# A change to a kernel

A Trainium2 kernel in Tile for eight cores. Each change is traced through the code before it is run; then its result is given, and at the end why.

## The inputs

From the reference program:

~~~python
D_MODEL = 1024
BATCH = 1
SEQ = 1024
DEPTH = 1
PLE_DIM = 256
ATTN_HEADS = 8
ATTN_KV_HEADS = 2
ATTN_HEAD_DIM = 64
ATTN_GROUPS = ATTN_HEADS // ATTN_KV_HEADS
WINDOW = 128
ATTN_BLOCK = 128
ROPE_THETA = 10000.0
DN_HEADS = 4
DN_HEAD_DIM = 128
DN_CONV = 4
DN_CHUNK = 64
D_FF = 4 * D_MODEL
EPS = 1e-6
ATTN_Q = ATTN_HEADS * ATTN_HEAD_DIM
ATTN_KV = ATTN_KV_HEADS * ATTN_HEAD_DIM
DN_W = DN_HEADS * DN_HEAD_DIM
MIX_WIDTH = ATTN_Q + DN_W
SPLIT_SIZES = (ATTN_Q, ATTN_KV, ATTN_KV, DN_W, DN_W, DN_W, DN_W, DN_HEADS, DN_HEADS)
D_IN = sum(SPLIT_SIZES)
CONV_CH = 3 * DN_W
kernel_name = "hybrid_swa_sink_gated_deltanet_block"
_drawn_inputs = setup_float32
def setup_float32(seed: int = 0) -> dict:
    key = jax.random.key(0)
    ks = jax.random.split(key, 20)
    f32 = jnp.float32
    nrm = lambda k, shape, s: jax.random.normal(k, shape, f32) * s
    gain = lambda k, shape: 1.0 + 0.02 * jax.random.normal(k, shape, f32)
    dt = jnp.exp(jax.random.uniform(ks[6], (DEPTH, DN_HEADS), f32, np.log(1e-3), np.log(1e-1)))
    return {
        "x": nrm(ks[0], (BATCH, SEQ, D_MODEL), 1.0),
        "p": nrm(ks[1], (DEPTH, BATCH, SEQ, PLE_DIM), 1.0),
        "norm_mix": gain(ks[2], (DEPTH, D_MODEL)),
        "w_in": nrm(ks[3], (DEPTH, D_MODEL, D_IN), D_MODEL ** -0.5),
        "conv_w": nrm(ks[4], (DEPTH, DN_CONV, CONV_CH), DN_CONV ** -0.5),
        "a_log": jnp.log(jax.random.uniform(ks[5], (DEPTH, DN_HEADS), f32, 1.0, 16.0)),
        "dt_bias": dt + jnp.log(-jnp.expm1(-dt)),
        "dn_norm": gain(ks[7], (DEPTH, DN_HEAD_DIM)),
        "sinks": nrm(ks[8], (DEPTH, ATTN_HEADS), 0.5),
        "w_o": nrm(ks[9], (DEPTH, MIX_WIDTH, D_MODEL), MIX_WIDTH ** -0.5),
        "norm_mlp": gain(ks[10], (DEPTH, D_MODEL)),
        "w_up": nrm(ks[11], (DEPTH, D_MODEL, D_FF), D_MODEL ** -0.5),
        "w_down": nrm(ks[12], (DEPTH, D_FF, D_MODEL), D_FF ** -0.5),
        "norm_ple": gain(ks[13], (DEPTH, D_MODEL)),
        "w_ple_gate": nrm(ks[14], (DEPTH, D_MODEL, D_MODEL), D_MODEL ** -0.5),
        "w_ple_proj": nrm(ks[15], (DEPTH, PLE_DIM, D_MODEL), PLE_DIM ** -0.5),
        "norm_final": gain(ks[16], (D_MODEL,)),
    }
def setup_float32(seed=0):
    import zlib
    import numpy as np
    out = dict(_drawn_inputs(seed))
    spreads = {}
    factors = {'norm_mix': 4.063,
     'dn_norm': 6.792,
     'sinks': 200.0,
     'norm_mlp': 11.824,
     'norm_ple': 200.0,
     'norm_final': 23.547,
     'p': 8.0,
     'w_ple_gate': 8.0,
     'w_ple_proj': 8.0}
    for name, (base, spread) in spreads.items():
        noise = np.random.default_rng([zlib.crc32(name.encode()), seed]).standard_normal(out[name].shape)
        drawn = base * np.exp(spread * noise) if base else spread * noise
        out[name] = __import__('jax').numpy.asarray(drawn.astype(out[name].dtype))
    for name, factor in factors.items():
        out[name] = (out[name] * factor).astype(out[name].dtype)
    return out
def setup_inputs():
    return {k: jnp.asarray(v).astype(jnp.bfloat16) for k, v in setup_float32(0).items()}
~~~

## The kernel

This version passes the check below. Parts that the changes do not touch are left out, as marked.

~~~python
import numpy as np
import ml_dtypes
from concourse import mybir, bass
from concourse.replica_groups import get_hbm_peer
BF = mybir.dt.bfloat16
F32 = mybir.dt.float32
ALU = mybir.AluOpType
ACTF = mybir.ActivationFunctionType
AX = mybir.AxisListType
EPS = 1e-6
def input_shard_spec():
    return {
        "p": (None, None, ("core_a", "core_b", "hbm"), None),
        "w_up": (None, None, "hbm"),
        "w_down": (None, "hbm", None),
    }
def _const_tables():
    r = np.arange(128)
    ident = np.eye(128)
    R = np.zeros((128, 128))
    for c in range(128):
        if c % 64 < 32:
# ... lines 23 to 27 left out
    for lev in range(7):
        n = 1 << lev
        M = ((r[:, None] // n) % 2 == 1) & (r[None, :] // n == r[:, None] // n - 1)
# ... lines 31 to 45 left out
def kernel(tc, ins, outs):
    nc = tc.nc
    out = outs[0]
    GROUPS = [list(range(8))]
# ... lines 50 to 54 left out
    with contextlib.ExitStack() as es:
        pool = es.enter_context(tc.sbuf_pool(name="main", bufs=1))
        wp = es.enter_context(tc.sbuf_pool(name="wstream", bufs=9))
        ps = es.enter_context(tc.psum_pool(name="ps", bufs=1))
        def sb(shape, dt, name, tag=None, bufs=None):
            if tag is None:
                return pool.tile(shape, dt, name=name)
            return pool.tile(shape, dt, name=name, tag=tag, bufs=bufs)
        def fA(name, n=512):
            return sb([128, n], F32, name, tag="fA", bufs=4)
        def fS(name, n=512):
            return sb([128, n], F32, name, tag="fS", bufs=3)
        def b1k(shape, name):
            return sb(shape, BF, name, tag="b1k", bufs=3)
        def bank(name, dt=F32, tag="A", bufs=None):
            bufs = {"A": 3, "B": 2, "S": 3}[tag]
            n = 512 if dt == F32 else 1024
            return ps.tile([128, n], dt, name=name, tag=tag, bufs=bufs)
        def flat(t):
            return t[:].rearrange("p h c -> p (h c)")
        x_d = ins["x"]
        w_in = ins["w_in"]
        V_, A_, P_, T_ = nc.vector, nc.scalar, nc.gpsimd, nc.tensor
        def wtile(name):
            return wp.tile([128, 8, 512], BF, name=name, tag="w")
# ... lines 80 to 87 left out
        for i in range(8):
            T_.matmul(pwarm[:], lhsT=Xl[0][:, 0, :], rhs=flat(Xl[0]), start=True, stop=True)
        com = sb([128, 11 * 128], BF, "com")
        A_.dma_start(out=com[:, 0:128], in_=common_d[:, 0:128])
        A_.dma_start(out=rows[0:8, :], in_=ins["norm_mix"][0, :].rearrange("(k p) -> k p", p=128))
        A_.dma_start(out=rows[8:56, :], in_=ins["conv_w"][0, :, :].rearrange("j (t p) -> (j t) p", p=128))
        dnb = sb([128, 1], BF, "dnb")
        P_.dma_start(out=dnb[:], in_=ins["dn_norm"][0, :].unsqueeze(1))
        sm = sb([128, 16], BF, "sm")
        A_.dma_start(out=com[:, 128:384], in_=common_d[:, 128:384])
        P_.dma_start(out=sm[:, 0:4], in_=ins["a_log"][0:1, :].broadcast_to([128, 4]))
        P_.dma_start(out=sm[:, 4:8], in_=ins["dt_bias"][0:1, :].broadcast_to([128, 4]))
        P_.dma_start(out=sm[:, 8:16], in_=ins["sinks"][0:1, :].broadcast_to([128, 8]))
        A_.preload_act_table_set("natural_log_exp_and_others")
        pid = nc.sync.partition_id()
        prev = (pid + 7) % 8
        x2 = sb([128, 2, 1024], BF, "x2")
        nc.sync.dma_start(out=x2[:, 1, :], in_=x_d[0, bass.ds(pid * 128, 128), :])
        nc.sync.dma_start(out=x2[:, 0, :], in_=x_d[0, bass.ds(prev * 128, 128), :])
        per = sb([128, 129], BF, "per")
        def wload(dst, lo, n, eng=nc.sync):
            eng.dma_start(out=dst, in_=w_in[0, :, lo : lo + n].rearrange("(k p) c -> p k c", p=128))
        wba = sb([128, 8, 8], BF, "wba")
        wk, wq, wv, wa, wkv, wz = [wtile(n) for n in ("wk", "wq", "wv", "wa", "wkv", "wz")]
        wload(wk[:, :, 0:256], 1280, 256)
        nc.sync.dma_start(out=per[:], in_=per_d[bass.ds(pid * 128, 128), :])
# ... lines 114 to 120 left out
        cs = sb([128, 2, 96], F32, "cs")
        nc.sync.dma_start(out=cs[:].rearrange("p b c -> p (b c)"), in_=cs_d[bass.ds(pid * 128, 128), :])
        wload(wz[:], 2304, 512)
        w_o = ins["w_o"]
        wo = []
        for i in range(2):
            t = wp.tile([128, 4, 1024], BF, name=f"wo{i}", tag="w")
            nc.sync.dma_start(out=t[:], in_=w_o[0, 512 * i : 512 * i + 512, :].rearrange("(t p) c -> p t c", p=128))
            wo.append(t)
        ident = com[:, 0:128]
        Rt = com[:, 128:256]
        triub = com[:, 256:384]
        ownm = com[:, 10 * 128 : 11 * 128]
        def lvl(l):
            return com[:, (3 + l) * 128 : (4 + l) * 128]
        ones = sb([128, 1], BF, "ones")
        V_.memset(ones[:], 1.0)
        onesf = sb([128, 128], F32, "onesf")
        V_.memset(onesf[:], 1.0)
        epst = sb([128, 1], F32, "epst")
        V_.memset(epst[:], EPS)
        nhalf = sb([128, 8], F32, "nhalf")
        V_.memset(nhalf[:], -0.5)
        LT = sb([128, 4, 128], BF, "LT", tag="tOn", bufs=8)
        On = [sb([128, 4, 128], BF, f"On{l}", tag="tOn", bufs=8) for l in range(7)]
        for l in range(2, 7):
            V_.memset(On[l][:], 0.0)
        pr = bank("rowsT", BF)
        T_.transpose(pr[:, 0:128], rows[:], ident)
        par = sb([128, 64], F32, "par")
        V_.tensor_copy(out=par[:], in_=pr[:, 0:64])
        gmix = par[:, 0:8]
        dnw = sb([128, 1], F32, "dnw")
        diag = sb([128, 48, 128], BF, "diag", tag="big12", bufs=1)
        def mkdiag(eng, base, tiles=range(4), after=None):
            for t in tiles:
                for j in range(4):
                  i = j * 12 + base + t
                  with tc.issue_after(after.ins) if after is not None else contextlib.nullcontext():
                    i_dg = eng.tensor_scalar(out=diag[:, i, :], in0=ident, scalar1=par[:, 8 + i : 9 + i], scalar2=0.5, op0=ALU.mult, op1=ALU.mult)
            return i_dg
        i_dgk = mkdiag(P_, 4)
        with tc.issue_after(i_dgk.ins):
            P_.tensor_copy(out=dnw[:], in_=dnb[:])
        uT = sb([128, 8, 256], BF, "uT", tag="u4", bufs=1)
        for i in range(2):
            xp = bank(f"xp1{i}", BF, tag="S")
            for k in range(4):
                T_.transpose(xp[:, k * 128 : (k + 1) * 128], x2[:, 1, (4 * i + k) * 128 : (4 * i + k + 1) * 128], ident)
            i_uto = V_.tensor_tensor(out=uT[:, 4 * i : 4 * i + 4, 128:256], in0=xp[:, 0:512].rearrange("p (k c) -> p k c", k=4),
                                     in1=gmix[:, 4 * i : 4 * i + 4].unsqueeze(2).broadcast_to([128, 4, 128]), op=ALU.mult)
        xp0 = bank("xp0", BF, tag="S")
        for k in range(8):
            T_.transpose(xp0[:, k * 128 : (k + 1) * 128], x2[:, 0, k * 128 : (k + 1) * 128], ident)
        with tc.issue_after(i_uto.ins):
            i_utp = V_.tensor_tensor(out=uT[:, :, 125:128], in0=xp0[:].rearrange("p (k c) -> p k c", k=8)[:, :, 125:128],
                                     in1=gmix.unsqueeze(2).broadcast_to([128, 8, 3]), op=ALU.mult)
        ssx = sb([128, 2], F32, "ssx")
        for blk in (1, 0):
            xsq = b1k([128, 1024], f"xsq{blk}")
            A_.activation(out=xsq[:], in_=x2[:, blk, :], func=ACTF.Square, scale=1.0 / 32, accum_out=ssx[:, blk : blk + 1])
        lnr = sb([128, 2], F32, "lnr")
        A_.activation(out=lnr[:], in_=ssx[:], func=ACTF.Ln, bias=epst[:])
        rs2 = sb([128, 2], F32, "rs2")
        i_rs2 = A_.activation(out=rs2[:], in_=lnr[:], func=ACTF.Exp, scale=-0.5)
        for k in range(6):
            with tc.issue_after(i_rs2.ins):
                i_u0c = A_.mul(out=uT[:, k, 0:125], in_=xp0[:, k * 128 : k * 128 + 125], mul=gmix[:, k : k + 1])
        flag = sb([128, 1], F32, "flag")
        with tc.issue_after(i_utp.ins):
            i_flag = V_.tensor_copy(out=flag[:], in_=per[:, 128:129])
        dgr = fA("dgr", 256)
        with tc.issue_after(i_flag.ins):
            V_.tensor_scalar(out=dgr[:, 0:128], in0=ident, scalar1=rs2[:, 0:1], scalar2=flag[:], op0=ALU.mult, op1=ALU.mult)
            i_dgr = V_.tensor_scalar(out=dgr[:, 128:256], in0=ident, scalar1=rs2[:, 1:2], scalar2=None, op0=ALU.mult)
        def dnproj_mm(nm, w, half, tag="B"):
            pp = bank(f"pp{nm}{half}", tag=tag)
            for tt in range(2):
                t = half * 2 + tt
                for k in range(8):
                    i_mm = T_.matmul(pp[:, tt * 131 : tt * 131 + 131], lhsT=w[:, k, t * 128 : (t + 1) * 128], rhs=uT[:, k, 125:256], start=k == 0, stop=k == 7)
            return pp, i_mm
        def dnproj_ev(xin, half, pp):
            return V_.tensor_tensor(out=xin[:, half * 2 : half * 2 + 2, 0:131], in0=pp[:, 0:262].rearrange("p (t c) -> p t c", t=2), in1=rb, op=ALU.mult)
        def dnproj(nm, w, after):
            xin = sb([128, 4, 132], BF, f"cin_{nm}")
            for half in range(2):
                with tc.issue_after(after.ins):
                    pp, i_mm = dnproj_mm(nm, w, half)
                dnproj_ev(xin, half, pp)
            return xin, i_mm
# ... lines 212 to 225 left out
        V_.tensor_copy(out=triuf[:], in_=triub)
# ... lines 227 to 234 left out
        A_.activation(out=ea[:], in_=sm[:, 0:4], func=ACTF.Exp)
        e1 = sb([128, 4], F32, "e1")
        A_.activation(out=e1[:], in_=ab[:], func=ACTF.Exp)
# ... lines 238 to 240 left out
        V_.scalar_tensor_tensor(out=spl[:], in0=ad[:], scalar=0.0, in1=l1[:], op0=ALU.max, op1=ALU.add)
        gt = sb([128, 4], F32, "gt")
        V_.scalar_tensor_tensor(out=gt[:], in0=spl[:], scalar=-1.0, in1=ea[:], op0=ALU.mult, op1=ALU.mult)
        rhalf = sb([128, 1], F32, "rhalf")
        V_.tensor_scalar(out=rhalf[:], in0=rown, scalar1=0.5, scalar2=None, op0=ALU.mult)
# ... lines 246 to 248 left out
        V_.tensor_scalar(out=beta[:], in0=beta[:], scalar1=0.5, scalar2=0.5, op0=ALU.mult, op1=ALU.add)
        gbx = sb([128, 4, 128], F32, "gbx", tag="fA", bufs=4)
        i_gbx = V_.tensor_copy(out=gbx[:], in_=gt[:].unsqueeze(2).broadcast_to([128, 4, 128]))
        def dnconv(nm, xin, base, tag="B"):
            a = sb([128, 4, 128], BF, f"act_{nm}")
            for half in range(2):
                pc = bank(f"pc{nm}{half}", tag=tag)
                for tt in range(2):
                    t = half * 2 + tt
                    for j in range(4):
                        i_pc = T_.matmul(pc[:, tt * 128 : (tt + 1) * 128], lhsT=diag[:, j * 12 + base + t, :], rhs=xin[:, t, j : j + 128], start=j == 0, stop=j == 3)
                th = fA(f"th_{nm}{half}", 256)
                with tc.issue_after(i_ln.ins):
                    A_.activation(out=th[:], in_=pc[:, 0:256], func=ACTF.Tanh)
                V_.scalar_tensor_tensor(out=flat(a)[:, half * 256 : half * 256 + 256], in0=th[:], scalar=1.0, in1=pc[:, 0:256], op0=ALU.add, op1=ALU.mult)
            return a, i_pc
# ... lines 265 to 272 left out
        V_.tensor_scalar(out=ngt[:], in0=pG[:, 0:4], scalar1=-1.0, scalar2=None, op0=ALU.mult)
        def sumsq(t, nm, after=None, after_a=None):
            p = bank(f"pss{nm}", tag="B")
            s2 = sb([128, 4, 128], BF, f"s2_{nm}", tag="s2", bufs=1)
            for half in range(2):
                sl = slice(half * 256, half * 256 + 256)
                with tc.issue_after(after_a.ins) if after_a is not None else contextlib.nullcontext():
                  i_s2 = A_.activation(out=flat(s2)[:, sl], in_=flat(t)[:, sl], func=ACTF.Square)
            for h in range(4):
              with tc.issue_after(after.ins) if after is not None else contextlib.nullcontext():
                T_.matmul(p[:, h : h + 1], lhsT=s2[:, h, :], rhs=ones[:], start=True, stop=True)
            se = sb([128, 4], F32, f"se_{nm}")
            V_.tensor_scalar(out=se[:], in0=p[:, 0:4], scalar1=EPS, scalar2=None, op0=ALU.add)
            return se, i_s2
# ... lines 287 to 291 left out
        D = sb([128, 4, 128], F32, "D", tag="f2", bufs=2)
# ... lines 293 to 300 left out
        V_.tensor_copy(out=glast[:], in_=pD[:].rearrange("p (h i) -> p h i", h=4)[:, :, 127])
        eG = sb([128, 4], F32, "eG")
        A_.activation(out=eG[:], in_=ngt[:], func=ACTF.Exp, scale=-1.0)
        dl = sb([128, 4], F32, "dl")
        A_.activation(out=dl[:], in_=glast[:], func=ACTF.Exp)
        kdl = sb([128, 4], F32, "kdl")
        V_.tensor_tensor(out=kdl[:], in0=glast[:], in1=ngt[:], op=ALU.add)
        A_.activation(out=kdl[:], in_=kdl[:], func=ACTF.Exp)
        r2 = sb([128, 4], F32, "r2")
        V_.reciprocal(out=r2[:], in_=se[:])
        rb2 = sb([128, 4], F32, "rb2")
        V_.tensor_tensor(out=rb2[:], in0=r2[:], in1=beta[:], op=ALU.mult)
        V = [sb([128, 2, 128], BF, f"V{c}") for c in range(2)]
        T = [sb([128, 2, 128], BF, f"T{c}") for c in range(2)]
# ... lines 315 to 344 left out
        for l in range(1, 7):
            n = 1 << l
            def blocks(ap, odd):
                return ap.rearrange("p (g two n) -> p g two n", two=2, n=n)[:, :, odd, :]
            for c in range(2):
                X = Xl[l - 1][:, 2 * c : 2 * c + 2, :]
# ... lines 351 to 373 left out
        mkdiag(V_, 8, after=i_gbx)
        mkdiag(V_, 0, after=i_gbx)
        rr = sb([128, 4], F32, "rr")
        P_.tensor_tensor(out=rr[:], in0=se[:], in1=nhalf[:, 0:4], op=ALU.pow)
# ... lines 378 to 383 left out
        def bc(t):
            return t[:, 0:4].unsqueeze(2).broadcast_to([128, 4, 128])
        def h4(p):
            return p[:, 0:512].rearrange("p (h c) -> p h c", h=4)
        pkt = bank("pkt", BF, tag="B")
        for h in range(4):
            T_.transpose(pkt[:, h * 128 : (h + 1) * 128], kT[:, h, :], ident)
        ktok = sb([128, 4, 128], BF, "ktok")
        A_.copy(out=flat(ktok), in_=pkt[:, 0:512])
        kg = sb([128, 4, 128], BF, "kg")
        for h in range(4):
            P_.tensor_scalar(out=kg[:, h, :], in0=ktok[:, h, :], scalar1=eG[:, h : h + 1], scalar2=-1.0, op0=ALU.mult, op1=ALU.mult)
        kd = sb([128, 4, 128], BF, "kd")
        for h in range(4):
            P_.tensor_scalar(out=kd[:, h, :], in0=ktok[:, h, :], scalar1=kds[:, h : h + 1], scalar2=1.0, op0=ALU.mult, op1=ALU.mult)
        vT, _ = dnconv("v", xin_v, 8)
        pvt = bank("pvt", BF, tag="B")
        for h in range(4):
            T_.transpose(pvt[:, h * 128 : (h + 1) * 128], vT[:, h, :], ident)
        vs = sb([128, 4, 128], BF, "vs")
        V_.tensor_tensor(out=vs[:], in0=pvt[:, 0:512].rearrange("p (h c) -> p h c", h=4), in1=bc(vsc), op=ALU.mult)
        dI = sb([128, 4, 128], BF, "dI")
        for h in range(4):
            P_.tensor_scalar(out=dI[:, h, :], in0=ident, scalar1=dl[:, h : h + 1], scalar2=1.0, op0=ALU.mult, op1=ALU.mult)
        wn = sb([128, 4, 128], BF, "wn")
        u = sb([128, 4, 128], BF, "u")
        ccin = sb([128, 4, 2, 192], BF, "ccin")
        for c in range(2):
            hs = slice(2 * c, 2 * c + 2)
            puw = bank(f"puw{c}")
            for i in range(2):
                T_.matmul(puw[:, i * 128 : (i + 1) * 128], lhsT=V[c][:, i, :], rhs=kg[:, 2 * c + i, :], start=True, stop=True)
            for i in range(2):
                T_.matmul(puw[:, 256 + i * 128 : 256 + (i + 1) * 128], lhsT=V[c][:, i, :], rhs=vs[:, 2 * c + i, :], start=True, stop=True)
            V_.tensor_copy(out=wn[:, hs, :], in_=puw[:, 0:256].rearrange("p (h c) -> p h c", h=2))
            A_.copy(out=u[:, hs, :], in_=puw[:, 256:512].rearrange("p (h c) -> p h c", h=2))
            pA = bank(f"pA{c}")
            T_.matmul(pA[:, 0:256], lhsT=ident, rhs=flat(dI)[:, 256 * c : 256 * c + 256], start=True, stop=False)
            for i in range(2):
                T_.matmul(pA[:, i * 128 : (i + 1) * 128], lhsT=wn[:, 2 * c + i, :], rhs=kd[:, 2 * c + i, :], start=False, stop=i == 1)
            for i in range(2):
                i_cc2 = T_.matmul(pA[:, 256 + i * 128 : 256 + (i + 1) * 128], lhsT=kd[:, 2 * c + i, :], rhs=u[:, 2 * c + i, :], start=True, stop=True)
            pA2 = pA[:, 0:256].rearrange("p (h c) -> p h c", h=2)
            V_.tensor_copy(out=ccin[:, hs, 0, 0:128], in_=pA2)
            A_.copy(out=ccin[:, hs, 1, 0:128], in_=pA2)
            i_cc = V_.tensor_copy(out=ccin[:, hs, :, 128:192], in_=pA[:, 256:512].rearrange("p (h two c) -> p h two c", h=2, two=2))
        def gate(dma, behind):
            tc.add_manual_dep(dma.ins, behind.ins.name, mybir.DependencyInfo(mybir.DependencyClass.Sync, mybir.DependencyReason.DATA), reason="keep the DMA queues free for the exchanges")
        wus = []
        def load_up(c, behind=None):
            wu = wp.tile([128, 8, 512], BF, name=f"wu{c}", tag="w")
            i_ld = nc.sync.dma_start(out=wu[:], in_=ins["w_up"][0, :, c * 512 : (c + 1) * 512].rearrange("(k p) c -> p k c", p=128))
            if behind is not None:
                gate(i_ld, behind)
            wus.append(wu)
        gbc = sb([128, 3, 1024], BF, "gbc")
        for i, nm in enumerate(["norm_mlp", "norm_ple"]):
            i_g = nc.sync.dma_start(out=gbc[:, i, :], in_=ins[nm][0:1, :].broadcast_to([128, 1024]))
            gate(i_g, i_cc)
        i_g = nc.sync.dma_start(out=gbc[:, 2, :], in_=ins["norm_final"][:].unsqueeze(0).broadcast_to([128, 1024]))
        pp_ = sb([128, 256], BF, "pple")
        i_pl = nc.sync.dma_start(out=pp_[:], in_=ins["p"][0, 0, :, :])
        gate(i_g, i_cc)
        gate(i_pl, i_cc)
        wpp = sb([128, 2, 1024], BF, "wpp")
        i_wp = nc.sync.dma_start(out=wpp[:], in_=ins["w_ple_proj"][0].rearrange("(k p) c -> p k c", p=128))
        gate(i_wp, i_cc)
        pz = bank("pz")
        def zproj(ks, after):
            for k in ks:
                with tc.issue_after(after.ins):
                    T_.matmul(pz[:], lhsT=uT[:, k, 128:256], rhs=wz[:, k, :], start=k == 0, stop=k == 7)
        zproj(range(3), i_cc2)
        rcv1 = sb([128, 8, 192], BF, "rcv1")
        with tc.collective(replica_groups=GROUPS, shared_outs=[rcv1[:]], sems=1) as cc:
            (rs,) = cc.sems
            inc = cc.remote_dma_broadcast_einops(rcv1[:], ccin[:].rearrange("p h two f -> p (h two) f"), remote_sem=rs, rearrange="R p S f -> S p R f")
            w_x1 = cc.wait_inc(rs, inc, acquire=[rcv1[:]])
        snd2 = sb([128, 8, 64], BF, "snd2")
        V_.memset(snd2[:, 0, :], 0.0)
        prb = sb([1, 2], BF, "prb")
        i_ps, i_cp = [None], [None]
        for r in range(1, 7):
            psn = bank(f"psn{r}")
            T_.matmul(psn[:, 0:64], lhsT=ident, rhs=rcv1[:, r, 128:192], start=True, stop=False)
            i_sc = T_.matmul(psn[:, 0:64], lhsT=rcv1[:, r, 0:128], rhs=rcv1[:, 0, 128:192] if r == 1 else snd2[:, r, :], start=False, stop=True)
            i_s7 = A_.copy(out=snd2[:, r + 1, :], in_=psn[:, 0:64])
            i_ps.append(i_sc)
            i_cp.append(i_s7)
        P_.tensor_copy(out=snd2[:, 1, :], in_=rcv1[:, 0, 128:192])
        rcv2 = sb([128, 8, 64], BF, "rcv2")
        with tc.collective(replica_groups=GROUPS, shared_outs=[rcv2[:]], sems=1) as cc:
            (rs,) = cc.sems
            inc = cc.remote_dma_broadcast_einops(rcv2[:], snd2[:], remote_sem=rs, rearrange="R p S f -> S p R f")
            cc.wait_inc(rs, inc, acquire=[rcv2[:]])
        load_up(0, i_s7)
        load_up(1)
# ... lines 481 to 483 left out
        for b in range(2):
            P_.tensor_scalar(out=csr[:, b, :], in0=cs[:, b, :], scalar1=rs2[:, b : b + 1], scalar2=1.0, op0=ALU.mult, op1=ALU.mult)
        qps = bank("qps", tag="S")
        for k in range(8):
          with tc.issue_after(i_lv[1].ins):
            T_.matmul(qps[:], lhsT=uT[:, k, 128:256], rhs=wa[:, k, :], start=k == 0, stop=k == 7)
        kvp = bank("kvp", tag="S")
        for b in (1, 0):
            for k in range(8):
              with tc.issue_after(i_lv[1].ins):
                T_.matmul(kvp[:, b * 256 : (b + 1) * 256], lhsT=uT[:, k, b * 128 : (b + 1) * 128], rhs=wkv[:, k, 0:256], start=k == 0, stop=k == 7)
        va = sb([128, 2, 128], BF, "va")
        for b in range(2):
            A_.mul(out=va[:, b, :], in_=kvp[:, b * 256 + 128 : (b + 1) * 256], mul=rs2[:, b : b + 1])
        t1 = fS("t1")
        t2 = fS("t2")
        qv = qps[:].rearrange("p (h two c) -> p h two c", two=2, c=32)
        t2v = t2[:].rearrange("p (h two c) -> p h two c", two=2, c=32)
        V_.tensor_tensor(out=t1[:].rearrange("p (h c) -> p h c", c=32), in0=qps[:].rearrange("p (h c) -> p h c", c=32),
                         in1=csr[:, 1, 0:32].unsqueeze(1).broadcast_to([128, 16, 32]), op=ALU.mult)
# ... lines 504 to 511 left out
        V_.tensor_tensor(out=t3[:, 0:256].rearrange("p (b h c) -> p b h c", b=2, c=32), in0=kv_.rearrange("p b (h c) -> p b h c", c=32),
                         in1=csr[:, :, 0:32].unsqueeze(2).broadcast_to([128, 2, 4, 32]), op=ALU.mult)
        kv5 = kv_.rearrange("p b (g two c) -> p b g two c", g=2, two=2)
        t35 = t3[:, 256:512].rearrange("p (b g two c) -> p b g two c", b=2, g=2, two=2)
        for i in range(2):
            V_.tensor_tensor(out=t35[:, :, :, i, :], in0=kv5[:, :, :, 1 - i, :], in1=csr[:, :, 32 + 32 * i : 64 + 32 * i].unsqueeze(2).broadcast_to([128, 2, 2, 32]), op=ALU.mult)
        ktk = sb([128, 256], BF, "ktk")
        V_.tensor_tensor(out=ktk[:], in0=t3[:, 0:256], in1=t3[:, 256:512], op=ALU.add)
        pqk = bank("pqk", BF, tag="S")
        for t in range(4):
            T_.transpose(pqk[:, t * 128 : (t + 1) * 128], qtk[:, t, :, :].rearrange("p g c -> p (g c)"), ident)
        for b in range(2):
            T_.transpose(pqk[:, 512 + b * 128 : 512 + (b + 1) * 128], ktk[:, b * 128 : (b + 1) * 128], ident)
        qr = sb([128, 4, 128], BF, "qr")
        kr = sb([128, 256], BF, "kr")
        if True:
            A_.copy(out=flat(qr), in_=pqk[:, 0:512])
            A_.copy(out=kr[:], in_=pqk[:, 512:768])
        xin_q, i_ppq = dnproj("q", wq, i_lv[2])
        qT, _ = dnconv("q", xin_q, 0)
        seq, _ = sumsq(qT, "q", i_ps[4], i_cp[2])
        oe0 = sb([128, 4], F32, "oe0")
        V_.tensor_scalar(out=oe0[:], in0=seq[:], scalar1=128.0 * EPS, scalar2=None, op0=ALU.mult)
        pkq = bank("pkq", tag="B")
        for h in range(4):
          with tc.issue_after(i_ps[1].ins):
            T_.matmul(pkq[:, h * 128 : (h + 1) * 128], lhsT=kT[:, h, :], rhs=qT[:, h, :], start=True, stop=True)
        aT = sb([128, 4, 128], BF, "aT")
        for h in range(4):
            V_.scalar_tensor_tensor(out=aT[:, h, :], in0=pkq[:, h * 128 : (h + 1) * 128], scalar=brr[:, h : h + 1], in1=D[:, h, :], op0=ALU.mult, op1=ALU.mult)
        qg = sb([128, 4, 128], BF, "qg")
        i_qg = V_.tensor_tensor(out=flat(qg), in0=flat(qT), in1=eGb[:], op=ALU.mult)
        with tc.issue_after(i_ps[5].ins):
            pQe = bank("pQe", tag="B")
            T_.matmul(pQe[:], lhsT=ident, rhs=flat(qg), start=True, stop=False)
            for h in range(4):
                i_qm = T_.matmul(pQe[:, h * 128 : (h + 1) * 128], lhsT=wn[:, h, :], rhs=aT[:, h, :], start=False, stop=h == 3)
        Qe = sb([128, 4, 128], BF, "Qe")
        i_qe = V_.tensor_copy(out=flat(Qe), in_=pQe[:])
        mixT = sb([128, 8, 128], BF, "mixT")
        mask = sb([128, 256], BF, "mask")
        with tc.issue_after(i_v.ins):
            V_.tensor_copy(out=mask[:, 0:128], in_=per[:, 0:128])
        with tc.issue_after(i_v.ins):
            V_.tensor_copy(out=mask[:, 128:256], in_=ownm)
        PT = sb([128, 4, 4, 128], BF, "PT")
        nsnk = sb([128, 4, 2], F32, "nsnk")
        with tc.issue_after(i_dgk.ins):
            P_.tensor_scalar(out=nsnk[:].rearrange("p a b -> p (a b)"), in0=sm[:, 8:16], scalar1=-1.0, scalar2=1.0, op0=ALU.mult, op1=ALU.mult)
        mx, nm, es_, rsum, den = [sb([128, 4, 2], F32, n) for n in ("mx", "nm", "es", "rsum", "den")]
        Ps = [sb([128, 2, 256], BF, f"P{h}") for h in range(4)]
        i_nm = None
        scs_all = []
        def exps(h0, after):
            for i in range(2):
                with tc.issue_after(after.ins):
                    i_ex = A_.activation(out=Ps[h0][:, i, :], in_=scs_all[h0 // 2][h0 % 2][:, i * 256 : (i + 1) * 256], func=ACTF.Exp, scale=0.125, bias=nm[:, h0, i : i + 1], accum_out=rsum[:, h0, i : i + 1])
            return i_ex
        for g in range(2):
            hs = slice(2 * g, 2 * g + 2)
            scs = []
            for par_ in range(2):
                h0 = g * 2 + par_
                sc = bank(f"sc{h0}", tag="A" if h0 == 3 else "S")
                scs.append(sc)
                for i in range(2):
                    t = 2 * par_ + i
                    with tc.issue_after((i_ps[2], i_ps[3], i_qm, i_qm)[h0].ins):
                        T_.matmul(sc[:, i * 256 : (i + 1) * 256], lhsT=ident, rhs=mask[:], start=True, stop=False)
                    T_.matmul(sc[:, i * 256 : (i + 1) * 256], lhsT=qr[64 * g : 64 * g + 64, t, :], rhs=kr[64 * g : 64 * g + 64, :], start=False, stop=True)
                with tc.issue_after((i_qg, i_qe, i_nm, i_nm)[h0].ins):
                    V_.tensor_reduce(out=mx[:, h0, :], in_=sc[:].rearrange("p (i c) -> p i c", i=2), axis=AX.X, op=ALU.max)
                i_nm = V_.scalar_tensor_tensor(out=nm[:, h0, :], in0=mx[:, h0, :], scalar=-0.125, in1=nsnk[:, h0, :], op0=ALU.mult, op1=ALU.min)
            scs_all.append(scs)
            V_.tensor_tensor(out=es_[:, hs, :], in0=nm[:, hs, :], in1=nsnk[:, hs, :], op=ALU.subtract)
            with tc.issue_after(i_s7.ins):
              i_es = A_.activation(out=es_[:, hs, :], in_=es_[:, hs, :], func=ACTF.Exp)
        exps(0, i_cp[4])
        exps(1, i_cp[6])
        i_ex = exps(2, i_cp[6])
        S = rcv2[:].rearrange("p (h two) c -> p h (two c)", h=4)
        po = bank("po")
        for h in range(4):
            sl = po[:, h * 128 : (h + 1) * 128]
            with tc.issue_after(i_sc.ins):
                T_.matmul(sl, lhsT=aT[:, h, :], rhs=u[:, h, :], start=True, stop=False)
            i_po = T_.matmul(sl, lhsT=Qe[:, h, :], rhs=S[:, h, :], start=False, stop=True)
        zproj(range(3, 8), i_po)
        osq = sb([128, 4], F32, "osq")
        junk = sb([128, 128], BF, "junk")
        for h in range(4):
            with tc.issue_after(i_ex.ins):
                i_sq = A_.activation(out=junk[:], in_=po[:, h * 128 : (h + 1) * 128], func=ACTF.Square, accum_out=osq[:, h : h + 1])
        zt = fS("zt")
        with tc.issue_after(i_sq.ins):
            i_zt = A_.activation(out=zt[:], in_=pz[:], func=ACTF.Tanh, scale=rhalf[:])
        exps(3, i_zt)
        oe = sb([128, 4], F32, "oe")
        orr = sb([128, 4], F32, "orr")
        on = sb([128, 4, 128], BF, "on")
        with tc.issue_after(i_nm.ins):
            V_.scalar_tensor_tensor(out=oe[:], in0=osq[:], scalar=1.0 / 128, in1=oe0[:], op0=ALU.mult, op1=ALU.add)
        P_.tensor_tensor(out=orr[:], in0=oe[:], in1=nhalf[:, 0:4], op=ALU.pow)
        V_.tensor_scalar(out=orr[:], in0=orr[:], scalar1=rhalf[:], scalar2=None, op0=ALU.mult)
        sz = sb([128, 4, 128], F32, "sz")
        V_.scalar_tensor_tensor(out=flat(sz), in0=zt[:], scalar=1.0, in1=pz[:], op0=ALU.add, op1=ALU.mult)
        for c in range(2):
            for h in (2 * c, 2 * c + 1):
                V_.scalar_tensor_tensor(out=on[:, h, :], in0=po[:, h * 128 : (h + 1) * 128], scalar=orr[:, h : h + 1], in1=sz[:, h, :], op0=ALU.mult, op1=ALU.mult)
            pOn = bank(f"pOn{c}", BF)
            for i in range(2):
                T_.transpose(pOn[:, i * 128 : (i + 1) * 128], on[:, 2 * c + i, :], ident)
            A_.mul(out=mixT[:, 4 + 2 * c : 6 + 2 * c, :].rearrange("p t q -> p (t q)"), in_=pOn[:, 0:256], mul=dnw[:])
        for g in range(2):
            hs = slice(2 * g, 2 * g + 2)
            with tc.issue_after(i_qe.ins):
                V_.tensor_tensor(out=den[:, hs, :], in0=rsum[:, hs, :], in1=es_[:, hs, :], op=ALU.add)
            V_.reciprocal(out=den[:, hs, :], in_=den[:, hs, :])
            for par_ in range(2):
                h0 = g * 2 + par_
                P = Ps[2 * g + par_]
                for i in range(2):
                    if g == 0:
                        P_.tensor_scalar(out=P[:, i, :], in0=P[:, i, :], scalar1=den[:, h0, i : i + 1], scalar2=1.0, op0=ALU.mult, op1=ALU.mult)
                    else:
                        V_.tensor_scalar(out=P[:, i, :], in0=P[:, i, :], scalar1=den[:, h0, i : i + 1], scalar2=None, op0=ALU.mult)
                pPT = bank(f"pPT{h0}", BF, tag="S")
                for i in range(2):
                    for b in range(2):
                      with tc.issue_after(i_po.ins):
                        T_.transpose(pPT[:, (i * 2 + b) * 128 : (i * 2 + b + 1) * 128], P[:, i, b * 128 : (b + 1) * 128], ident)
                if g == 0:
                    V_.tensor_copy(out=PT[:, h0, :, :].rearrange("p i q -> p (i q)"), in_=pPT[:, 0:512])
                else:
                    A_.copy(out=PT[:, h0, :, :].rearrange("p i q -> p (i q)"), in_=pPT[:, 0:512])
            pO = bank(f"pO{g}", tag="S")
            for hh in range(4):
                par_, i = hh // 2, hh % 2
                for b in range(2):
                    T_.matmul(pO[64 * i : 64 * i + 64, par_ * 128 : (par_ + 1) * 128], lhsT=va[:, b, 64 * g : 64 * g + 64], rhs=PT[:, g * 2 + par_, i * 2 + b, :], start=b == 0, stop=b == 1)
            A_.copy(out=mixT[:, 2 * g : 2 * g + 2, :].rearrange("p t q -> p (t q)"), in_=pO[:, 0:256])
        ph = [bank(f"ph{i}", tag="S") for i in range(2)]
        for i in range(2):
            T_.matmul(ph[i][:], lhsT=ident, rhs=x2[:, 1, i * 512 : (i + 1) * 512], start=True, stop=False)
        with tc.issue_after(i_po.ins):
            for i in range(2):
                for k in range(4):
                    T_.matmul(ph[i][:], lhsT=mixT[:, 4 + k, :], rhs=wo[1][:, k, i * 512 : (i + 1) * 512], start=False, stop=False)
        H = sb([128, 3, 1024], F32, "H", tag="big12", bufs=1)
        h1, h2, h3 = H[:, 0, :], H[:, 1, :], H[:, 2, :]
        def sumsq_half(src, i, st, name):
            jk = sb([128, 512], BF, f"jk_{name}{i}", tag="jk", bufs=2)
            A_.activation(out=jk[:], in_=src, func=ACTF.Square, scale=1.0 / 32, accum_out=st[:, i : i + 1])
        def rstd(st, name):
            s1 = sb([128, 1], F32, f"s1_{name}")
            P_.tensor_scalar(out=s1[:], in0=st[:, 0:1], scalar1=st[:, 1:2], scalar2=EPS, op0=ALU.add, op1=ALU.add)
            rv = sb([128, 1], F32, f"rv_{name}")
            P_.tensor_tensor(out=rv[:], in0=s1[:], in1=nhalf[:, 0:1], op=ALU.pow)
            return rv
        def gain_quarter(src, i, idx, g_, name, dst):
            sl = slice(i * 256, (i + 1) * 256)
            V_.tensor_tensor(out=g_[:, sl], in0=src, in1=gbc[:, idx, sl], op=ALU.mult)
            pt = bank(f"pt_{name}{i}", BF, tag="A")
            for k in range(2):
                T_.transpose(pt[:, k * 128 : (k + 1) * 128], g_[:, i * 256 + k * 128 : i * 256 + (k + 1) * 128], ident)
            i_gt = A_.copy(out=dst[:, 2 * i : 2 * i + 2, :].rearrange("p k c -> p (k c)"), in_=pt[:, 0:256])
            return i_gt
        hg = b1k([128, 1024], "hg")
        mT = b1k([128, 8, 128], "mT")
        st1 = sb([128, 2], F32, "st1")
        for i in range(2):
            for k in range(4):
                T_.matmul(ph[i][:], lhsT=mixT[:, k, :], rhs=wo[0][:, k, i * 512 : (i + 1) * 512], start=False, stop=k == 3)
            for q in range(2):
                sl = slice(i * 512 + q * 256, i * 512 + q * 256 + 256)
                i_mt = gain_quarter(ph[i][:, q * 256 : q * 256 + 256], 2 * i + q, 0, hg, "m", mT)
        with tc.issue_after(i_mt.ins):
          for i in range(2):
            sumsq_half(ph[i][:], i, st1, "m")
          for i in range(2):
            A_.copy(out=h1[:, i * 512 : (i + 1) * 512], in_=ph[i][:])
        rm = rstd(st1, "m")
        rm2 = sb([128, 1], F32, "rm2")
        V_.tensor_tensor(out=rm2[:], in0=rm[:], in1=rm[:], op=ALU.mult)
        def to_peer(cc, dst, src, sem):
            for arm in tc.SwitchCoreId([mybir.EngineType.Pool], n=128):
                peer = get_hbm_peer(arm.pa)
                cc.remote_dma(dst, src, remote_sem=sem, pid=peer.peer_pid, routing_id=peer.peer_routing_id, dma_engine_mask=peer.peer_dma_mask)
        pT_ = b1k([128, 8, 128], "pTr")
        with tc.collective(replica_groups=GROUPS, shared_outs=[pT_[:]], sems=1, alternate_barrier_sems=True) as cc:
            to_peer(cc, pT_[:], mT[:], cc.sems[0])
            cc.wait_inc(cc.sems[0], 16, acquire=[pT_[:]], expected_ns=2500)
        i_pt = P_.tensor_copy(out=prb[:, 0:1], in_=pT_[0:1, 0, 0:1])
        w_dn = ins["w_down"]
        wds = []
        for i in range(2):
            for c in range(2):
                wd = wp.tile([128, 8, 512], BF, name=f"wd{i}{c}", tag="w")
# ... lines 710 to 718 left out
        def up(src, nm):
            ats = []
            for c in range(4):
# ... lines 722 to 729 left out
                ats.append(at)
            return ats, i_up
        def down(ats, i, nm):
            pd = bank(f"pd{nm}{i}", tag="S")
            for ff in range(16):
                T_.matmul(pd[:], lhsT=ats[ff // 4][:, (ff % 4) * 128 : (ff % 4 + 1) * 128], rhs=wds[2 * i + ff // 8][:, ff % 8, :], start=ff == 0, stop=ff == 15)
            return pd
        at_o, i_up = up(mT, "o")
        at_p, _ = up(pT_, "p")
        sndp = sb([128, 1024], F32, "sndp", tag="u4", bufs=1)
        rcvp = sb([128, 1024], F32, "rcvp")
        with tc.collective(replica_groups=GROUPS, shared_outs=[rcvp[:]], sems=2, alternate_barrier_sems=True) as cc:
            for i in range(2):
                sl = slice(i * 512, (i + 1) * 512)
                pd = down(at_p, i, "p")
                A_.copy(out=sndp[:, sl], in_=pd[:])
                to_peer(cc, rcvp[:, sl], sndp[:, sl], cc.sems[i])
            for i in range(2):
                cc.wait_inc(cc.sems[i], 16, acquire=[rcvp[:, i * 512 : (i + 1) * 512]], expected_ns=2500)
        ppt = bank("ppt", BF, tag="S")
        for k in range(2):
          with tc.issue_after(i_up.ins):
            T_.transpose(ppt[:, k * 128 : (k + 1) * 128], pp_[:, k * 128 : (k + 1) * 128], ident)
        pTt = sb([128, 256], BF, "pTt")
        A_.copy(out=pTt[:], in_=ppt[:, 0:256])
# ... lines 755 to 775 left out
        V_.tensor_scalar(out=rnh[:], in0=rn[:], scalar1=0.5, scalar2=None, op0=ALU.mult)
# ... lines 777 to 787 left out
        of = b1k([128, 1024], "of")
# ... lines 789 to 792 left out
        ev = [wp.tile([128, 8, 512], BF, name=f"every{i}", tag="w") for i in range(2)]
# ... lines 794 to 800 left out
~~~

## The check

Each version is built for the chip and then run in the instruction-level simulator with its race detector on. The run must end, and the outputs must be finite and agree with the reference within bounds. A version can fail by a data race, a semaphore race, a deadlock, NaN or inf, wrong values, a read of memory that it has not written, or a refusal by the build. The simulator fills memory that was never written with NaN and refuses most reads of bytes that still belong to an earlier tile. Tile gives a tile its slot at its first write; tiles of one tag take their slots in the order in which the code first writes them, while other ready work may be reordered; a deadlock over slots is found when the kernel is built.

## Change 1, to the kernel above

~~~diff
--- before.py
+++ after.py
@@ -133,6 +133,8 @@
         ownm = com[:, 10 * 128 : 11 * 128]
         def lvl(l):
             return com[:, (3 + l) * 128 : (4 + l) * 128]
+        zero = sb([128, 128], BF, "zero")
+        P_.memset(zero[:], 0.0)
         ones = sb([128, 1], BF, "ones")
         V_.memset(ones[:], 1.0)
         onesf = sb([128, 128], F32, "onesf")
@@ -452,7 +454,8 @@
         def zproj(ks, after):
             for k in ks:
                 with tc.issue_after(after.ins):
-                    T_.matmul(pz[:], lhsT=uT[:, k, 128:256], rhs=wz[:, k, :], start=k == 0, stop=k == 7)
+                    i_z = T_.matmul(pz[:], lhsT=uT[:, k, 128:256], rhs=wz[:, k, :], start=k == 0, stop=k == 7)
+            return i_z
         zproj(range(3), i_cc2)
         rcv1 = sb([128, 8, 192], BF, "rcv1")
         with tc.collective(replica_groups=GROUPS, shared_outs=[rcv1[:]], sems=1) as cc:
@@ -529,9 +532,6 @@
             A_.copy(out=kr[:], in_=pqk[:, 512:768])
         xin_q, i_ppq = dnproj("q", wq, i_lv[2])
         qT, _ = dnconv("q", xin_q, 0)
-        seq, _ = sumsq(qT, "q", i_ps[4], i_cp[2])
-        oe0 = sb([128, 4], F32, "oe0")
-        V_.tensor_scalar(out=oe0[:], in0=seq[:], scalar1=128.0 * EPS, scalar2=None, op0=ALU.mult)
         pkq = bank("pkq", tag="B")
         for h in range(4):
           with tc.issue_after(i_ps[1].ins):
@@ -541,6 +541,9 @@
             V_.scalar_tensor_tensor(out=aT[:, h, :], in0=pkq[:, h * 128 : (h + 1) * 128], scalar=brr[:, h : h + 1], in1=D[:, h, :], op0=ALU.mult, op1=ALU.mult)
         qg = sb([128, 4, 128], BF, "qg")
         i_qg = V_.tensor_tensor(out=flat(qg), in0=flat(qT), in1=eGb[:], op=ALU.mult)
+        zproj([3], i_ps[1])
+        zproj([4], i_ps[4])
+        zproj([5], i_ps[6])
         with tc.issue_after(i_ps[5].ins):
             pQe = bank("pQe", tag="B")
             T_.matmul(pQe[:], lhsT=ident, rhs=flat(qg), start=True, stop=False)
@@ -548,6 +551,13 @@
                 i_qm = T_.matmul(pQe[:, h * 128 : (h + 1) * 128], lhsT=wn[:, h, :], rhs=aT[:, h, :], start=False, stop=h == 3)
         Qe = sb([128, 4, 128], BF, "Qe")
         i_qe = V_.tensor_copy(out=flat(Qe), in_=pQe[:])
+        S = rcv2[:].rearrange("p (h two) c -> p h (two c)", h=4)
+        po = bank("po")
+        for h in range(4):
+            sl = po[:, h * 128 : (h + 1) * 128]
+            with tc.issue_after(i_sc.ins):
+                T_.matmul(sl, lhsT=aT[:, h, :], rhs=u[:, h, :], start=True, stop=False)
+            i_po = T_.matmul(sl, lhsT=Qe[:, h, :], rhs=S[:, h, :], start=False, stop=True)
         mixT = sb([128, 8, 128], BF, "mixT")
         mask = sb([128, 256], BF, "mask")
         with tc.issue_after(i_v.ins):
@@ -576,9 +586,9 @@
                 scs.append(sc)
                 for i in range(2):
                     t = 2 * par_ + i
-                    with tc.issue_after((i_ps[2], i_ps[3], i_qm, i_qm)[h0].ins):
+                    with tc.issue_after((i_ps[2], i_ps[3], i_ps[6], i_po)[h0].ins):
                         T_.matmul(sc[:, i * 256 : (i + 1) * 256], lhsT=ident, rhs=mask[:], start=True, stop=False)
-                    T_.matmul(sc[:, i * 256 : (i + 1) * 256], lhsT=qr[64 * g : 64 * g + 64, t, :], rhs=kr[64 * g : 64 * g + 64, :], start=False, stop=True)
+                    i_s3 = T_.matmul(sc[:, i * 256 : (i + 1) * 256], lhsT=qr[64 * g : 64 * g + 64, t, :], rhs=kr[64 * g : 64 * g + 64, :], start=False, stop=True)
                 with tc.issue_after((i_qg, i_qe, i_nm, i_nm)[h0].ins):
                     V_.tensor_reduce(out=mx[:, h0, :], in_=sc[:].rearrange("p (i c) -> p i c", i=2), axis=AX.X, op=ALU.max)
                 i_nm = V_.scalar_tensor_tensor(out=nm[:, h0, :], in0=mx[:, h0, :], scalar=-0.125, in1=nsnk[:, h0, :], op0=ALU.mult, op1=ALU.min)
@@ -587,25 +597,30 @@
             with tc.issue_after(i_s7.ins):
               i_es = A_.activation(out=es_[:, hs, :], in_=es_[:, hs, :], func=ACTF.Exp)
         exps(0, i_cp[4])
-        exps(1, i_cp[6])
-        i_ex = exps(2, i_cp[6])
-        S = rcv2[:].rearrange("p (h two) c -> p h (two c)", h=4)
-        po = bank("po")
-        for h in range(4):
-            sl = po[:, h * 128 : (h + 1) * 128]
-            with tc.issue_after(i_sc.ins):
-                T_.matmul(sl, lhsT=aT[:, h, :], rhs=u[:, h, :], start=True, stop=False)
-            i_po = T_.matmul(sl, lhsT=Qe[:, h, :], rhs=S[:, h, :], start=False, stop=True)
-        zproj(range(3, 8), i_po)
+        i_ex = exps(1, i_cp[6])
+        i_zl = zproj(range(6, 8), i_s3)
+        ph = [bank(f"ph{i}", tag="B") for i in range(2)]
+        for i in range(2):
+          with tc.issue_after(i_zl.ins):
+            T_.matmul(ph[i][:], lhsT=ident, rhs=x2[:, 1, i * 512 : (i + 1) * 512], start=True, stop=False)
+        def keep(n, after):
+            for i in range(n):
+                with tc.issue_after(after.ins):
+                    T_.matmul(ph[i % 2][:], lhsT=zero[:], rhs=x2[:, 1, 0:512], start=False, stop=False)
+        keep(2, i_zl)
         osq = sb([128, 4], F32, "osq")
         junk = sb([128, 128], BF, "junk")
         for h in range(4):
             with tc.issue_after(i_ex.ins):
                 i_sq = A_.activation(out=junk[:], in_=po[:, h * 128 : (h + 1) * 128], func=ACTF.Square, accum_out=osq[:, h : h + 1])
+        i_ex = exps(2, i_sq)
+        i_ex = exps(3, i_ex)
         zt = fS("zt")
-        with tc.issue_after(i_sq.ins):
+        with tc.issue_after(i_ex.ins):
             i_zt = A_.activation(out=zt[:], in_=pz[:], func=ACTF.Tanh, scale=rhalf[:])
-        exps(3, i_zt)
+        seq, _ = sumsq(qT, "q", i_po, i_sq)
+        oe0 = sb([128, 4], F32, "oe0")
+        V_.tensor_scalar(out=oe0[:], in0=seq[:], scalar1=128.0 * EPS, scalar2=None, op0=ALU.mult)
         oe = sb([128, 4], F32, "oe")
         orr = sb([128, 4], F32, "orr")
         on = sb([128, 4, 128], BF, "on")
@@ -620,7 +635,8 @@
                 V_.scalar_tensor_tensor(out=on[:, h, :], in0=po[:, h * 128 : (h + 1) * 128], scalar=orr[:, h : h + 1], in1=sz[:, h, :], op0=ALU.mult, op1=ALU.mult)
             pOn = bank(f"pOn{c}", BF)
             for i in range(2):
-                T_.transpose(pOn[:, i * 128 : (i + 1) * 128], on[:, 2 * c + i, :], ident)
+                i_tp = T_.transpose(pOn[:, i * 128 : (i + 1) * 128], on[:, 2 * c + i, :], ident)
+            keep(1, i_tp)
             A_.mul(out=mixT[:, 4 + 2 * c : 6 + 2 * c, :].rearrange("p t q -> p (t q)"), in_=pOn[:, 0:256], mul=dnw[:])
         for g in range(2):
             hs = slice(2 * g, 2 * g + 2)
@@ -631,7 +647,7 @@
                 h0 = g * 2 + par_
                 P = Ps[2 * g + par_]
                 for i in range(2):
-                    if g == 0:
+                    if h0 == 2:
                         P_.tensor_scalar(out=P[:, i, :], in0=P[:, i, :], scalar1=den[:, h0, i : i + 1], scalar2=1.0, op0=ALU.mult, op1=ALU.mult)
                     else:
                         V_.tensor_scalar(out=P[:, i, :], in0=P[:, i, :], scalar1=den[:, h0, i : i + 1], scalar2=None, op0=ALU.mult)
@@ -639,24 +655,19 @@
                 for i in range(2):
                     for b in range(2):
                       with tc.issue_after(i_po.ins):
-                        T_.transpose(pPT[:, (i * 2 + b) * 128 : (i * 2 + b + 1) * 128], P[:, i, b * 128 : (b + 1) * 128], ident)
-                if g == 0:
-                    V_.tensor_copy(out=PT[:, h0, :, :].rearrange("p i q -> p (i q)"), in_=pPT[:, 0:512])
-                else:
-                    A_.copy(out=PT[:, h0, :, :].rearrange("p i q -> p (i q)"), in_=pPT[:, 0:512])
+                        i_tp = T_.transpose(pPT[:, (i * 2 + b) * 128 : (i * 2 + b + 1) * 128], P[:, i, b * 128 : (b + 1) * 128], ident)
+                keep(2, i_tp)
+                V_.tensor_copy(out=PT[:, h0, :, :].rearrange("p i q -> p (i q)"), in_=pPT[:, 0:512])
             pO = bank(f"pO{g}", tag="S")
             for hh in range(4):
                 par_, i = hh // 2, hh % 2
                 for b in range(2):
-                    T_.matmul(pO[64 * i : 64 * i + 64, par_ * 128 : (par_ + 1) * 128], lhsT=va[:, b, 64 * g : 64 * g + 64], rhs=PT[:, g * 2 + par_, i * 2 + b, :], start=b == 0, stop=b == 1)
+                    i_tp = T_.matmul(pO[64 * i : 64 * i + 64, par_ * 128 : (par_ + 1) * 128], lhsT=va[:, b, 64 * g : 64 * g + 64], rhs=PT[:, g * 2 + par_, i * 2 + b, :], start=b == 0, stop=b == 1)
+            keep(2, i_tp)
             A_.copy(out=mixT[:, 2 * g : 2 * g + 2, :].rearrange("p t q -> p (t q)"), in_=pO[:, 0:256])
-        ph = [bank(f"ph{i}", tag="S") for i in range(2)]
-        for i in range(2):
-            T_.matmul(ph[i][:], lhsT=ident, rhs=x2[:, 1, i * 512 : (i + 1) * 512], start=True, stop=False)
-        with tc.issue_after(i_po.ins):
-            for i in range(2):
-                for k in range(4):
-                    T_.matmul(ph[i][:], lhsT=mixT[:, 4 + k, :], rhs=wo[1][:, k, i * 512 : (i + 1) * 512], start=False, stop=False)
+        for k in (0, 1, 4, 5, 6, 7):
+            for i in range(2):
+                T_.matmul(ph[i][:], lhsT=mixT[:, k, :], rhs=wo[k // 4][:, k % 4, i * 512 : (i + 1) * 512], start=False, stop=False)
         H = sb([128, 3, 1024], F32, "H", tag="big12", bufs=1)
         h1, h2, h3 = H[:, 0, :], H[:, 1, :], H[:, 2, :]
         def sumsq_half(src, i, st, name):
@@ -680,7 +691,7 @@
         mT = b1k([128, 8, 128], "mT")
         st1 = sb([128, 2], F32, "st1")
         for i in range(2):
-            for k in range(4):
+            for k in range(2, 4):
                 T_.matmul(ph[i][:], lhsT=mixT[:, k, :], rhs=wo[0][:, k, i * 512 : (i + 1) * 512], start=False, stop=k == 3)
             for q in range(2):
                 sl = slice(i * 512 + q * 256, i * 512 + q * 256 + 256)
~~~

### Trace

1. Hunks in order.
 - New SBUF tile `zero` [128,128] BF, cleared by `P_.memset`.
 - `zproj` now binds and returns `i_z`.
 - `sumsq(qT, "q", ...)` and `oe0` leave their place before `pkq`.
 - `zproj([3])`, `([4])` and `([5])` are issued among the `psn` chain.
 - `S`, `po` (PSUM tag A) and its eight matmuls move up, before the scores.
 - The score anchors become `i_ps[6]` and `i_po`, and `i_s3` is bound.
 - `exps(2)` moves behind the Squares, and `exps(3)` moves ahead of the `zt` Tanh. `ph` moves up and changes from tag S to tag B. `keep` adds zero matmuls into `ph`.
 - `sumsq(qT, "q", i_po, i_sq)` and `oe0` reappear after the `zt` Tanh.
 - `keep` calls follow `pOn`, `pPT` and `pO`. The `P` scaling engine and the PT copies change.
 - The `ph` accumulation covers k = 0, 1, 4..7 early and k = 2, 3 late.

2. `zero`: is it written before it is read, and is it legal? `P_.memset(zero[:], 0.0)` writes all 128x128 elements, in SBUF, which GpSimd may write. The reader is `lhsT=zero[:]` in `keep`, 128 by 128 BF against `x2[:, 1, 0:512]`, which is loaded by DMA. The output is [128,512] F32, one full bank. The product is 0 times finite inputs, so nothing is added to `ph`. The growth is 256 bytes per partition. Closed by the memset line.

3. `zproj`: are all k from 0 to 7 run once? The calls are `range(3)`, `[3]`, `[4]`, `[5]` and `range(6, 8)`, giving 0,1,2 then 3, 4, 5, then 6,7. `start` is true only at k=0 and `stop` only at k=7. Every list is non-empty, so `return i_z` is bound. `i_zl` names k=7, and its anchor `i_s3` is the last score matmul of h0=3, already bound. Closed by `zproj(range(6, 8), i_s3)`.

4. PSUM tag A, 3 slots. Does the moved `po` starve anything? Code order is now `pz`, `psn1`..`psn6`, `po`, `sc3`, `pOn0`, `pOn1`. `pz` holds one slot until `sz`. The `psn` tiles rotate through the other two, each freed by `A_.copy(out=snd2[:, r + 1, :], ...)`. `po` takes one freed slot and `sc3` the other. `pOn0` then needs a slot: `sc3` is freed after `exps(3)`, whose inputs are `sc3`, `nm` and the Act queue position after `exps(2)`. Neither needs `pOn0`. With tag A alone, the order proceeds.

5. Score anchors: the h0=3 mask matmul follows `i_po`, and `i_po` needs `rcv2`, the second exchange, and `Qe`. `snd2` comes from the `psn` chain, not from scores. `Qe` needs `pQe`, whose anchor is `i_ps[5]`. No score feeds those, so this anchor makes no cycle. The second mask matmul of h0=2 is behind `i_ps[6]`, also upstream. Closed.

6. PSUM tag S, 3 slots. `ph` left this tag, so after `sc0`, `sc1` and `sc2` the next users are `pPT0`, `pPT1`, `pO0`, `pPT2`, `pPT3`, `pO1`. Each is freed by a V or A copy. The three score tiles are freed by `exps(0)`, `exps(1)` and `exps(2)`, which do not need `pPT`. Closed by the rotation.

7. PSUM tag B, 2 slots, from `bufs = {"A": 3, "B": 2, "S": 3}[tag]`. Who uses it from `dnproj("q")` on, in code order? Up to `pssq` they are `ppq0`, `ppq1` (default `tag="B"`), `pcq0`, `pcq1` (default `tag="B"`), `pkq`, `pQe`, then `ph0`, `ph1`, then `pssq`. The last one comes from `p = bank(f"pss{nm}", tag="B")` inside `sumsq`, now called after the `ph` tiles are created and written.
 - `pkq` is freed by the four `aT` operations, and `pQe` by the `Qe` copy. So `ph0` and `ph1` take the two slots with `T_.matmul(ph[i][:], lhsT=ident, ..., start=True, stop=False)`.
 - With both slots held by `ph`, can `pssq` get one? Its first write is `T_.matmul(p[:, h : h + 1], lhsT=s2[:, h, :], rhs=ones[:], ...)`, in code after the first writes of `ph0` and `ph1`. It must take the slot of a released `ph`.

8. When is `ph0` released? Its last accesses are the i=0 matmuls at k=2,3, the `gain_quarter` reads, `sumsq_half(ph[i][:], ...)` and `A_.copy(out=h1[...], in_=ph[i][:])`. The k=4..7 matmuls read `mixT[:, k, :]`. Those columns are written by `A_.mul(out=mixT[:, 4 + 2 * c : 6 + 2 * c, :]..., in_=pOn[:, 0:256], mul=dnw[:])`. `pOn` transposes `on`, and `on` is scaled by `orr`. `orr` is the power of `oe`, and `oe` is computed with `in1=oe0[:]`. `oe0` is `seq` times 128*EPS, and `seq` is `se`, read from `p[:, 0:4]`, which is `pssq`.

9. So the cycle is: `pssq` waits for a `ph` slot; `ph0` and `ph1` wait for `mixT[:, 4:8]`; that waits for `on`, `orr`, `oe`, `oe0`, `seq`, `pssq`. Could `pssq` be first written before `ph` instead? Tiles of one tag are first written in code order, so no: `ph0` and `ph1` come first. Did the old text avoid it? There `sumsq(qT, "q")` stood before `pkq`, and `ph` was in tag S, so `pssq` preceded every long-lived holder. The `rr` path uses the earlier k `sumsq`, so it does not enter.

10. Does any other B user help by releasing? After `pQe` nothing else printed sits in tag B before `ph`. A third slot does not exist: 3+2+3 are the 8 banks. Lines 481-483 and others left out come before `ph`, so they cannot free it.

11. Remaining places. `P` scaling: h0=2 on GpSimd and the rest on VectorE, all SBUF operands, legal. The PT copies on VectorE read one PSUM tensor, legal. The `ph` sum covers k = 0,1,4,5,6,7 then 2,3, each once, with `stop` at k=3. The index `wo[k // 4][:, k % 4, ...]` is right: k=4 gives `wo[1][:, 0]`. Values would be sound if the program could be scheduled.

12. Weighing. The tag-B slot cycle is certain on every schedule that keeps code order for first writes, and it is met when the kernel is built. No race or wrong value was found ahead of it. Forecast: a deadlock over the two B slots, `pssq` against `ph0` and `ph1`.

Verdict before the run: it deadlocks (chance of passing: 3 in 100).

### Result

The version deadlocked.

~~~text
concourse.bass_interp.DeadlockException: Deadlock detected!
Tile pssq_1018 (needed by I-1022, InstMatmult from kernel.py::285) is waiting for a slot of tag 'B' of pool 'ps' (bufs=2); all of that tag's slots are held by ph0_1000, ph1_1001.
If the tiles on a line above must be live at the same time, raise bufs= for their tag or give some of them another tag.
Core 0, ins I-1023, InstMatmult from kernel.py::285 deadlocked waiting for instruction I-1022, InstMatmult from kernel.py::285 to start in instruction I-1023
Core 0, ins I-1024, InstMatmult from kernel.py::285 deadlocked waiting for instruction I-1023, InstMatmult from kernel.py::285 to start in instruction I-1024
Core 0, ins I-1027, InstTensorScalarPtr from kernel.py::287 deadlocked waiting for instruction I-1024, InstMatmult from kernel.py::285 to complete in instruction I-1027
Core 0, ins I-1027, InstTensorScalarPtr from kernel.py::287 deadlocked waiting for instruction I-1023, InstMatmult from kernel.py::285 to complete in instruction I-1027
Core 0, ins I-1027, InstTensorScalarPtr from kernel.py::287 deadlocked waiting for instruction 
~~~

## Trying a fix

Steps 7 to 9 of the trace found this: `pssq_1018`, wanted by I-1022, is the tile that waits, and `ph0_1000` and `ph1_1001` are the holders of tag B's two slots. One repair is to write and read `pssq` before `ph1` needs a slot.

~~~diff
--- before.py
+++ after.py
@@ -599,4 +599,7 @@
         exps(0, i_cp[4])
         i_ex = exps(1, i_cp[6])
+        seq, _ = sumsq(qT, "q", i_po, i_ex)
+        oe0 = sb([128, 4], F32, "oe0")
+        V_.tensor_scalar(out=oe0[:], in0=seq[:], scalar1=128.0 * EPS, scalar2=None, op0=ALU.mult)
         i_zl = zproj(range(6, 8), i_s3)
         ph = [bank(f"ph{i}", tag="B") for i in range(2)]
@@ -619,7 +622,4 @@
         with tc.issue_after(i_ex.ins):
             i_zt = A_.activation(out=zt[:], in_=pz[:], func=ACTF.Tanh, scale=rhalf[:])
-        seq, _ = sumsq(qT, "q", i_po, i_sq)
-        oe0 = sb([128, 4], F32, "oe0")
-        V_.tensor_scalar(out=oe0[:], in0=seq[:], scalar1=128.0 * EPS, scalar2=None, op0=ALU.mult)
         oe = sb([128, 4], F32, "oe")
         orr = sb([128, 4], F32, "orr")
~~~

Tag B's first writes become `pQe`, `pssq`, `ph0`, `ph1`. `pssq` is released by `se`, which needs only `qT`, `ones` and the anchors `i_po` and `i_ex`, all upstream of `ph`. `ph1` may wait for that read, but nothing before it needs `ph1`. `oe0` keeps its value. The remaining risk is a second fault in the reordered exchange and attention code, or a later tag-B user in the left-out lines; neither appears likely. Chance of passing: 88 in 100.

The patched version passed the check.

The pass confirms that taking `pssq` before `ph` removes the deadlock, with `ph` still in tag `B`; it was not run on a chip. The patch cures the fault for the check. It gives up the late place of the q `sumsq`: its Squares now follow `exps(1)` instead of the `po` Squares, and the first write of `ph1` waits for the read into `se`. The other hunks were not tested alone. No other place to mend shows.

## Why change 1 failed

The deciding rule is slot assignment at first write, in code order among tiles of one tag, given with the check: when all slots of the tag are held, a tile written later gets one only when a holder is released, and here inputs of both holders, `mixT[:, 4:8]`, depend on that later tile.

In the kernel before change 1, `sumsq(qT, ...)` stood before `pkq`, and `ph` used tag `S`.

On a chip. The build stops while the instructions are being ordered, so no program exists and nothing reaches a chip.

The trace in hindsight. Steps 7 to 9 decided it, and they hold.

Step 10 is loose where it says that the left-out lines come before `ph`: those from 710 on come after it. They also come after the `pssq` matmuls and after the last printed accesses of `ph`, so they cannot release a slot earlier. The recount agrees: `zproj` runs k = 0 to 7 once each, 3+2+3 makes eight banks, and `zero` takes 256 bytes per partition.

The remark in step 9 that the `rr` path uses "the earlier k `sumsq`" rests on left-out lines, since the call that defines `se` is not printed; the cycle does not depend on it. The patched version passed, so no second fault was hidden behind this one in the check.

To carry over. When a change gives long-lived accumulators a tag with few slots and moves another tile of that tag below them, follow the accumulators' inputs backwards. If the inputs of every holder of the tag's slots need the later tile, the build deadlocks.
